# Fused layer: gated linear recurrence, retention, cross-attention and output projection

A Trainium2 kernel in Tile, and a series of changes to it. Each change is traced through the code, then its result is given.

The kernel streams weight slabs through `stp`, splits each into a high and a low `F32R` part with `split`, and multiplies them against split activations on the Tensor Engine. The tails of the recurrence, retention and attention are Python generators; `task` queues them and `poll` emits their stages between the dense matmuls, using an estimated Tensor Engine time kept in `now`. PSUM is divided into `p_acc`, `p_tr`, `p_sc` and `p_o`, and most working tiles share the 16 slots of `wk`. Results of the three branches meet in the DRAM buffer `mixT`, which the output projection reads. Tile supplies the semaphores and slots, and the start-up part holds Activation, DVE and Pool to code order through `manual_schedule`.

## The inputs

The reference program's inputs, by name, type and shape:

~~~text
x_prompt: float32 [1, 2048, 1024]
x_sample: float32 [1, 64, 1024]
mem_prompt: float32 [1, 256, 1024]
state_hgrn: float32 [1, 1, 8, 128, 128]
state_ret: float32 [1, 1, 4, 64, 128]
cache_mem_k: float32 [1, 1, 256, 4, 128]
cache_mem_v: float32 [1, 1, 256, 4, 128]
norm_g: float32 [1, 1024]
w_in: float32 [1, 1024, 6656]
lb_logits: float32 [2, 1024]
hg_norm_g: float32 [1, 1024]
rt_norm_g: float32 [1, 512]
mem_norm_g: float32 [1, 1024]
w_mem_k: float32 [1, 1024, 512]
w_mem_v: float32 [1, 1024, 512]
w_out: float32 [1, 2048, 1024]
final_norm_g: float32 [1024]
~~~

## The kernel

This version passes the check below. Parts that the changes do not touch are left out, as marked.

~~~python
from contextlib import ExitStack
import concourse.bass as bass
import concourse.tile as tile
from concourse import mybir
from concourse._compat import with_exitstack
F32 = mybir.dt.float32
F32R = mybir.dt.float32r
U8 = mybir.dt.uint8
AF = mybir.ActivationFunctionType
ALU = mybir.AluOpType
AX = mybir.AxisListType
PSUM = bass.MemoryType.PSUM
P = 128
D = 1024
KT = 8
SEQ = 2048
DEC = 64
NTOK = SEQ + DEC
PAST = 1024
NMEM = 256
SUB = 16
EPS = 1e-6
HQ, HF, HI, HG = 0, 1024, 2048, 3072
RQ, RK, RV, RG = 4096, 4352, 4608, 5120
XQ, XG = 5632, 6144
GROUPS = [
# ... lines 27 to 29 left out
E_OFF = [0, 128, 224, 288]
HP = 250
D_PR = 1.5
# ... lines 33 to 38 left out
N_WARM = 12
# ... lines 40 to 42 left out
D_ST = 4.5
# ... lines 44 to 55 left out
def layer_kernel(ctx: ExitStack, tc: tile.TileContext, io: dict):
    nc = tc.nc
    V, S, G, T = nc.vector, nc.scalar, nc.gpsimd, nc.tensor
# ... lines 59 to 63 left out
    const = ctx.enter_context(tc.tile_pool(name="const", bufs=1))
    wk = ctx.enter_context(tc.tile_pool(name="wk", bufs=16))
    sm = ctx.enter_context(tc.tile_pool(name="sm", bufs=3))
    p_acc = ctx.enter_context(tc.tile_pool(name="p_acc", bufs=3, space=PSUM))
    p_tr = ctx.enter_context(tc.tile_pool(name="p_tr", bufs=2, space=PSUM))
    p_sc = ctx.enter_context(tc.tile_pool(name="p_sc", bufs=1, space=PSUM))
    p_o = ctx.enter_context(tc.tile_pool(name="p_o", bufs=2, space=PSUM))
    ph1 = ctx.enter_context(ExitStack())
    vpool = ph1.enter_context(tc.tile_pool(name="vpool", bufs=9))
    qep = ph1.enter_context(tc.tile_pool(name="qep", bufs=1))
    stt_p = ph1.enter_context(tc.tile_pool(name="stt_p", bufs=5))
    hpool = ph1.enter_context(tc.tile_pool(name="hpool", bufs=1))
    wpool = ph1.enter_context(tc.tile_pool(name="wpool", bufs=6))
    stp = ph1.enter_context(tc.tile_pool(name="stp", bufs=3))
    now = [0.0]
    pend = []
    def pe(us):
        now[0] += us
    def task(cls, gen, delay):
        prev = last.get(cls)
        t = {"t": now[0] + delay, "gen": gen, "prev": prev, "stage": 0}
        last[cls] = t
        pend.append(t)
    last = {}
    def eligible(t):
        p = t["prev"]
        return p is None or p["stage"] < 0 or p["stage"] > t["stage"]
    def poll(force=False):
        while pend:
            ok = [t for t in pend if eligible(t)]
            t = min(ok, key=lambda t: t["t"])
            if t["t"] > now[0]:
                if not force:
                    return
                now[0] = t["t"]
            with tc.high_priority(offset=HP):
                d = next(t["gen"], None)
            if d is None:
                pend.remove(t)
                t["stage"] = -1
                t["prev"] = None
            else:
                t["stage"] += 1
                t["t"] = now[0] + d
    def store(dst, src, delay=D_ST):
        def g():
            dma(dst, src)
            return
            yield
        task(None, g(), delay)
# ... lines 114 to 117 left out
    def w_fetch(now_=0):
        while wpos["dma"] < min(len(wsrc), wpos["split"] + max(now_, wpos["ahead"])):
            i = wpos["dma"]
            wst[i] = stp.tile([P, 1024], F32, tag="st", name="wst")
            dma(wst[i], wsrc[i][0])
            wpos["dma"] += 1
    def w_pump():
        while wpos["split"] < len(wsrc):
            i = wpos["split"]
            n, tag = wsrc[i][1:]
            if tag == "w":
                if not wpos["credit"]:
                    break
                wpos["credit"] -= 1
                hi = wpool.tile([P, 1024], F32R, tag="whi", name="whi")
                lo = wpool.tile([P, 1024], F32R, tag="wlo", name="wlo")
            elif tag == "v":
                if tag not in allow:
                    break
                w_fetch()
                parts_ = [[vpool.tile([P, 512], F32R, tag="v", name="v") for _ in range(2)] for _ in range(2)]
                st = wst.pop(i)
                for k in range(2):
                    split(parts_[0][k], parts_[1][k], st[:, k * 512:(k + 1) * 512])
                wt[i] = parts_
                wpos["split"] += 1
                w_fetch()
                continue
            else:
                if tag not in allow:
                    break
                if not allow[tag]:
                    allow[tag] += [allow_alloc(tag), 0]
                (hi_, lo_), j = allow[tag]
                allow[tag][1] += 1
                hi, lo = hi_[:, j * 1024:(j + 1) * 1024], lo_[:, j * 1024:(j + 1) * 1024]
            w_fetch(1)
            split(hi, lo, wst.pop(i))
            wt[i] = (hi.rearrange("p (k n) -> p k n", n=n), lo.rearrange("p (k n) -> p k n", n=n))
            wpos["split"] += 1
            w_fetch()
    def allow_alloc(tag):
        return [t.rearrange("p k n -> p (k n)") for t in h_tile(tag)]
    wnext = [0]
    def w_get(n):
        i = wnext[0]
        wnext[0] += n
        return list(range(i, i + n))
    def w_rel():
        wpos["credit"] += 1
        w_pump()
    cols = const.tile([P, 44], F32, name="cols")
    dma(cols, io["cols"])
    cst = const.tile([P, 396], F32, name="cst")
# ... lines 172 to 175 left out
    mask = const.tile([P, 512], U8, name="mask")
    ones = const.tile([P, P], F32, name="ones")
    G.memset(ones, 1.0)
    nhalf = const.tile([P, 4], F32, name="nhalf")
    G.memset(nhalf, -0.5)
    a_buf = []
    for i in range(2):
        a = const.tile([P, 512], F32, name=f"abuf{i}")
        V.memset(a, 0.0)
        a_buf.append(a)
    r2 = const.tile([P, 2, 256], F32, name="r2")
    G.memset(r2, 0.0)
    scb = p_sc.tile([P, 512], F32, name="scb")
    V.memset(scb, 0.0)
    warm = p_o.tile([P, 512], F32, tag="ob", name="warm")
    for _ in range(N_WARM):
        T.matmul(warm[:, 0:P], ones, ones, start=True, stop=True)
    s_prompt = [const.tile([P, P], F32, name=f"sp{h}") for h in range(8)]
    def slot(dt=F32):
        return wk.tile([P, 512], dt, tag="s", name="s")
    def small(n, tag):
        return sm.tile([P, n], F32, tag=tag, name=tag, bufs=2 if n == 32 else 3)
    def acc():
        return p_acc.tile([P, 512], F32, tag="acc", name="acc")
    def trp():
        return p_tr.tile([P, 512], F32, tag="tr", name="tr")
    def obank():
        return p_o.tile([P, 512], F32, tag="ob", name="ob")
    def rsqrt_small(out, in_, n, scale, eps):
        G.tensor_scalar(out=out, in0=in_, scalar1=scale, scalar2=eps, op0=ALU.mult, op1=ALU.add)
        G.tensor_tensor(out=out, in0=out, in1=nhalf[0:out.shape[0], 0:n], op=ALU.pow)
    def split(hi, lo, src):
        S.copy(hi, src)
        V.tensor_tensor(out=lo, in0=src, in1=hi.bitcast(F32), op=ALU.subtract)
    def gemm_col(wi, ht, nt, rel=False, ps=None):
        w = wt[wi]
        ps = ps or acc()
# ... lines 213 to 237 left out
    def fold(dst, ps):
        t = slot()
        S.copy(t[0:DEC], ps[DEC:P])
        V.tensor_tensor(out=dst, in0=ps[0:DEC], in1=t[0:DEC], op=ALU.add)
    def gemm_tok(ws, ht, o, L, rel=False):
        ps = acc()
        n = 0
# ... lines 245 to 266 left out
    def stats_g(chunks, c0, gap):
        for i, src in enumerate(chunks):
            L = src.shape[0]
# ... lines 270 to 279 left out
    def prep_load(xT, v=False):
        nt = xT.shape[1]
        per = 512 // nt if nt < 512 else 1
        out = []
        for k0 in range(0, KT, per):
            st = vpool.tile([P, 512], F32, tag="v", name="xv") if v else slot()
            st = st[:, 0:per * nt].rearrange("p (k n) -> p k n", k=per)
            dma(st, xT[k0 * 128:(k0 + per) * 128].rearrange("(k p) n -> p k n", p=P))
            out += [st[:, j, :] for j in range(per)]
        return out
    def rs_tok(tots, lens, c0):
        rsp = trp()
        o = 0
        for i, L in enumerate(lens):
            for j, tot in enumerate(tots):
                T.matmul(rsp[0:L, i:i + 1], tot[:, o:o + L], ones[:, 0:1], start=(j == 0), stop=(j == len(tots) - 1))
                pe(0.107)
            o += L
        rs_fin(rsp, len(lens), c0)
    def rs_fin(rsp, n, c0):
        rs = rsall[:, c0:c0 + n]
        V.tensor_scalar(out=rs, in0=rsp[:, 0:n], scalar1=1.0 / D, scalar2=EPS, op0=ALU.mult, op1=ALU.add)
        G.tensor_tensor(out=rs, in0=rs, in1=nhalf[:, 0:n], op=ALU.pow)
    def rs_diag(lens, c0):
        dg = slot()
        o = 0
        for i, L in enumerate(lens):
            V.tensor_scalar(out=dg[0:L, o:o + L], in0=ident[0:L, 0:L], scalar1=rsall[0:L, c0 + i:c0 + i + 1], scalar2=None, op0=ALU.mult)
            o += L
        return dg
    def rs_bcast(dg, lens):
        bcp = trp()
        o = 0
        for i, L in enumerate(lens):
            T.matmul(bcp[:, o:o + L], ones[0:L, :], dg[0:L, o:o + L], start=True, stop=True)
            pe(0.213)
            o += L
        bcs = slot()
        S.copy(bcs[:, 0:o], bcp[:, 0:o])
        return bcs
    def h_split(ht, sts, bcs, nt):
        for kk in range(KT + 1):
            if kk < KT:
                st = sts[kk]
                V.scalar_tensor_tensor(out=st, in0=st, scalar=ng[:, kk:kk + 1], in1=bcs[:, 0:nt], op0=ALU.mult, op1=ALU.mult)
                S.copy(ht[0][:, kk, 0:nt], st)
            if kk:
                V.tensor_tensor(out=ht[1][:, kk - 1, 0:nt], in0=sts[kk - 1], in1=ht[0][:, kk - 1, 0:nt].bitcast(F32), op=ALU.subtract)
            if kk == KT and nt == 320:
                S.copy(hstk[0][:, :, DEC:P], ht[1][:, :, 256:320].bitcast(F32))
            yield kk
    def prep_h(ht, lens, c0, xT, sts, tot, delay, gap, done):
        if sts is None:
            while not rsdone.issuperset(range(c0, c0 + len(lens))):
# ... lines 334 to 345 left out
    def h_tile(tag):
        return [hpool.tile([P, KT, n], F32R, tag=f"{tag}{i}", name=f"h{tag}{i}") for i, n in enumerate({"a": (512, 512), "b": (640, 576)}[tag])]
    hstk = []
    def x_chunks(t0_, nt):
        out = []
        o = 0
        while o < nt:
            t = t0_ + o
            if t < SEQ:
                out.append(io["x_prompt"][0, t:t + 128, :])
                o += 128
            else:
                out.append(io["x_sample"][0])
                o += DEC
        return out
    def subchunks(tok0, nt):
        out = []
        o = 0
        while o < nt:
            L = 128 if tok0 + o < SEQ else DEC
            out.append((o, L))
            o += L
        return out
    def gate_from(ps, nt):
        gs = slot()
        with tc.high_priority(offset=HP):
            S.activation(gs[:, 0:nt], ps[:, 0:nt], AF.Tanh, scale=0.5)
            V.scalar_tensor_tensor(out=gs[:, 0:nt], in0=gs[:, 0:nt], scalar=1.0, in1=ps[:, 0:nt], op0=ALU.add, op1=ALU.mult)
        return gs
    def bc(ap, shape):
        return ap.to_broadcast(shape)
    abi = [0]
    def hgrn_gemm(h, wf, wq, wg, ht, tok0, nt, vt, rel):
# ... lines 379 to 387 left out
        F = slot()
        Gt = slot()
        K = tf
# ... lines 391 to 410 left out
        M = sm.tile([P, 4, 36], F32, tag="M", name="M", bufs=2)[:, 0:nch, :]
# ... lines 412 to 418 left out
        Wd = small(4, "Wd")
        V.tensor_tensor(out=Wd[:, 0:nch], in0=Te[:, :, 0], in1=M[:, :, 8], op=ALU.mult)
        V.tensor_tensor(out=K[:, 0:ntp], in0=K[:, 0:ntp], in1=Gt[:, 0:ntp], op=ALU.mult)
        k4 = K[:, 0:ntp].rearrange("p (c e t w) -> p c e t w", e=4, t=2, w=SUB)
        V.tensor_tensor(out=k4[:, :, :, 1, :], in0=k4[:, :, :, 1, :],
                        in1=bc(rT[:, :, 1:8:2].rearrange("p c (e o) -> p c e o", o=1), [P, nch, 4, SUB]), op=ALU.mult)
        kch = Gt
        V.tensor_tensor(
            out=kch[:, 0:ntp].rearrange("p (c e w) -> p c e w", e=4, w=32),
            in0=K[:, 0:ntp].rearrange("p (c e w) -> p c e w", e=4, w=32),
            in1=bc(M[:, :, 8:36:9].rearrange("p c (e o) -> p c e o", o=1), [P, nch, 4, 32]), op=ALU.mult)
        poll()
        psq = gemm_col(wq, ht, nt, rel)
        Q = slot()
        S.activation(Q[:, 0:nt], psq[:, 0:nt], AF.Tanh, scale=0.5)
        V.scalar_tensor_tensor(out=Q[:, 0:nt], in0=Q[:, 0:nt], scalar=1.0, in1=psq[:, 0:nt], op0=ALU.add, op1=ALU.mult)
        if ntp > nt:
            G.memset(Q[:, nt:ntp], 0.0)
        V.tensor_tensor(out=Q[:, 0:ntp], in0=Q[:, 0:ntp], in1=F[:, 0:ntp], op=ALU.mult)
        Qe = qep.tile([P, 4, 320], F32, tag="Qe", name="Qe")
        q4 = Q[:, 0:ntp].rearrange("p (c a w) -> p c a w", a=8, w=SUB)
        for e in range(4):
            na = 8 - 2 * e
            V.tensor_tensor(
                out=Qe[:, 0:nch, E_OFF[e]:E_OFF[e] + na * SUB].rearrange("p c (a w) -> p c a w", w=SUB),
                in0=q4[:, :, 2 * e:8, :],
                in1=bc(M[:, :, 9 * e + 2 * e:9 * e + 8].rearrange("p c (a o) -> p c a o", o=1), [P, nch, na, SUB]), op=ALU.mult)
        qst = F
        c_from = 1 if tok0 == 0 else 0
        V.tensor_tensor(
            out=qst[:, 0:ntp].rearrange("p (c w) -> p c w", w=128)[:, c_from:, :],
            in0=Qe[:, c_from:nch, 0:128], in1=bc(Te[:, c_from:, 0:1], [P, nch - c_from, 128]), op=ALU.mult)
        poll()
        psg = gemm_col(wg, ht, nt, rel)
        gs = gate_from(psg, nt)
        task("hg", hgrn_tail(h, tok0, nt, vt, K, kch, Qe, qst, gs, Wd), max(0.5, t_f + D_HG0 - now[0]))
        poll()
    def hgrn_tail(h, tok0, nt, vt, K, kch, Qe, qst, gs, Wd):
        subs = subchunks(tok0, nt)
        nch = len(subs)
        ntp = nch * 128
        trk = trp()
        for c in range(nch):
            T.transpose(trk[:, c * 128:(c + 1) * 128], kch[:, c * 128:(c + 1) * 128], ident)
            pe(0.107)
        kT = slot()
        S.copy(kT[:, 0:ntp], trk[:, 0:ntp])
        for c in range(nch):
            for e in range(4):
                T.matmul(scb[32 * e:32 * e + 32, c * 128 + 32 * e:(c + 1) * 128], K[:, c * 128 + 32 * e:c * 128 + 32 * e + 32],
                         Qe[:, c, E_OFF[e]:E_OFF[e] + 128 - 32 * e], start=True, stop=True, tile_position=(0, 32 * e))
                pe((128 - 32 * e) / 600.0)
        A = a_buf[abi[0] % 2]
        abi[0] += 1
        V.copy_predicated(out=A[:, 0:ntp], mask=mask[:, 0:ntp], data=scb[:, 0:ntp])
        yield D_HG1
        db = obank()
        for c in range(nch):
            T.matmul(db[:, c * 128:(c + 1) * 128], kT[:, c * 128:(c + 1) * 128], vt[c], start=True, stop=True)
            pe(0.213)
        st = []
        for c, (o, L) in enumerate(subs):
            if tok0 + o == 0:
                prev = None
            elif L == DEC:
                prev = stt_p.tile([P, P], F32, tag="S", name="Ss")
                dma(prev, io["state_hgrn"][0, 0, h])
            elif c == 0:
                prev = stt_p.tile([P, P], F32, tag="S", name="Sc")
                G.tensor_copy(prev, s_prompt[h])
            else:
                prev = st[-1][1]
            if L == 128 and (c == nch - 1 or tok0 + o + 128 == SEQ):
                nxt = s_prompt[h]
            else:
                nxt = stt_p.tile([P, P], F32, tag="S", name="Sn")
            st.append((prev, nxt))
            d = db[:, c * 128:(c + 1) * 128]
            if prev is None:
                V.tensor_copy(nxt, d)
            else:
                V.scalar_tensor_tensor(out=nxt, in0=prev, scalar=Wd[:, c:c + 1], in1=d, op0=ALU.mult, op1=ALU.add)
            if L == DEC:
                store(io["o_shg_s"][0, 0, h], nxt, 2.0)
            elif tok0 + o + 128 == SEQ:
                store(io["o_shg_p"][0, 0, h], nxt, 2.0)
        yield D_HG2
        ob = obank()
        for c in range(nch):
            first = st[c][0] is None
            T.matmul(ob[:, c * 128:(c + 1) * 128], A[:, c * 128:(c + 1) * 128], vt[c], start=True, stop=first)
            pe(0.213)
            if not first:
                T.matmul(ob[:, c * 128:(c + 1) * 128], qst[:, c * 128:(c + 1) * 128], st[c][0], start=False, stop=True)
                pe(0.213)
        ss = small(4, "ss4")
        on = kT
        for c in range(nch):
            S.activation(on[:, c * 128:(c + 1) * 128], ob[:, c * 128:(c + 1) * 128], AF.Square, accum_out=ss[:, c:c + 1])
        rs = small(4, "rs4")
        rsqrt_small(rs[:, 0:nch], ss[:, 0:nch], nch, 1.0 / 128, 4 * EPS)
        V.tensor_tensor(
            out=on[:, 0:ntp].rearrange("p (c w) -> p c w", w=128),
            in0=ob[:, 0:ntp].rearrange("p (c w) -> p c w", w=128),
            in1=bc(rs[:, 0:nch].rearrange("p (c o) -> p c o", o=1), [P, nch, 128]), op=ALU.mult)
        yield D_HG3
        tro = trp()
        for c in range(nch):
            T.transpose(tro[:, c * 128:(c + 1) * 128], on[:, c * 128:(c + 1) * 128], ident)
            pe(0.107)
        V.scalar_tensor_tensor(out=gs[:, 0:nt], in0=tro[:, 0:nt], scalar=hgg[:, h:h + 1], in1=gs[:, 0:nt], op0=ALU.mult, op1=ALU.mult)
        store(mixT[h * 128:(h + 1) * 128, tok0:tok0 + nt], gs[:, 0:nt])
    def retention(ws, ht, tok0, nt, vt, R, dtab, last_tile):
        for c, (o, L) in enumerate(subchunks(tok0, nt)):
            t = tok0 + o
            ti = t // 128
            ct_ = sm.tile([P, 96], F32, tag="cs", name="cs", bufs=2)
            dma(ct_[0:L], io["rope"][ti, 0:L])
            cosb = ct_[0:L, 0:32].rearrange("p (a b) -> p a b", a=1)
            nsin = ct_[0:L, 32:64].rearrange("p (a b) -> p a b", a=1)
            sinb = ct_[0:L, 64:96].rearrange("p (a b) -> p a b", a=1)
            ps = gemm_tok(ws, ht, o, L, last_tile and o + L == nt)
            if L == DEC:
                pf = slot()
                fold(pf[0:L], ps)
                ps = pf
            r = slot()
            tmp = slot()
            V.tensor_tensor(out=r[0:L].rearrange("p (a b) -> p a b", b=32), in0=ps[0:L].rearrange("p (a b) -> p a b", b=32),
                            in1=bc(cosb, [L, 16, 32]), op=ALU.mult)
            pv = ps[0:L].rearrange("p (a t b) -> p a t b", t=2, b=32)
            tv = tmp[0:L].rearrange("p (a t b) -> p a t b", t=2, b=32)
            V.tensor_tensor(out=tv[:, :, 0, :], in0=pv[:, :, 1, :], in1=bc(nsin, [L, 8, 32]), op=ALU.mult)
            V.tensor_tensor(out=tv[:, :, 1, :], in0=pv[:, :, 0, :], in1=bc(sinb, [L, 8, 32]), op=ALU.mult)
            V.tensor_tensor(out=r[0:L], in0=r[0:L], in1=tmp[0:L], op=ALU.add)
            kd = slot()
            V.tensor_tensor(out=kd[0:L, 0:256].rearrange("p (h d) -> p h d", h=4), in0=r[0:L, 256:512].rearrange("p (h d) -> p h d", h=4),
                            in1=bc(kdec[L][0:L].rearrange("p (h o) -> p h o", o=1), [L, 4, 64]), op=ALU.mult)
            task("rt", retention_tail(t, L, vt[c], r, kd, R[0 if L == 128 else 1], dtab), D_RT0)
            poll()
    def retention_tail(t, L, v, r, kd, R, dtab):
        first = t == 0
        sample = L == DEC
        tr = trp()
        for j in range(4):
            T.transpose(tr[:, j * 128:j * 128 + L], r[0:L, j * 128:(j + 1) * 128], ident[0:L, 0:L])
            pe(0.107)
        trv = tr.rearrange("p (j l) -> p j l", j=4)
        q2 = q2b[(t // 128) % 2]
        S.copy(q2[0:64, :, 0:L], trv[0:64, 0:2, 0:L])
        S.copy(q2[64:128, :, 128:128 + L], trv[64:128, 0:2, 0:L])
        kq = slot()
        kqv = kq.rearrange("p (a b) -> p a b", a=4)
        S.copy(kqv[:, 0:2, 0:L], trv[:, 2:4, 0:L])
        if not first:
            V.tensor_tensor(out=kqv[:, 2:4, 0:L], in0=trv[:, 0:2, 0:L], in1=qdec[:, :, 0:L], op=ALU.mult)
        yield D_RT1
        for p in range(2):
            if sample:
                for hh in range(2):
                    T.matmul(scb[0:L, p * 256 + hh * 128:p * 256 + hh * 128 + L], kqv[:, p, 0:L], q2[:, p, hh * 128:hh * 128 + L], start=True, stop=True)
            else:
                T.matmul(scb[:, p * 256:(p + 1) * 256], kqv[:, p, :], q2[:, p, :], start=True, stop=True)
            pe(0.426)
        sd = slot()
        sdv = sd.rearrange("p (a b) -> p a b", a=4)
        V.tensor_tensor(out=sdv[0:L, :, 0:L], in0=scb.rearrange("p (a b) -> p a b", a=4)[0:L, :, 0:L],
                        in1=dtab.rearrange("p (a b) -> p a b", a=4)[0:L, :, 0:L], op=ALU.mult)
        db = obank()
        dv = db[:, 0:256].rearrange("p (a b) -> p a b", a=2)
        for h in range(4):
            p, hh = h // 2, h % 2
            T.matmul(dv[64 * hh:64 * hh + 64, p, :], kd[0:L, h * 64:(h + 1) * 64], v[0:L, h * 128:(h + 1) * 128], start=True, stop=True)
            pe(0.213)
        yield D_RT2
        ob = obank()
        for p in range(2):
            if not first:
                T.matmul(ob[0:L, p * 256:(p + 1) * 256], kqv[:, 2 + p, 0:L], R[:, p, :], start=True, stop=False)
                pe(0.426)
            for hh in range(2):
                h = 2 * p + hh
                T.matmul(ob[0:L, h * 128:(h + 1) * 128], sdv[0:L, h, 0:L], v[0:L, h * 128:(h + 1) * 128], start=first, stop=first or hh == 1)
                pe(0.213)
        for hh in range(2):
            sl = slice(64 * hh, 64 * hh + 64)
            if first:
                V.tensor_copy(R[sl, :, 128 * hh:128 * hh + 128], dv[sl])
            else:
                for p in range(2):
                    blk = R[sl, p, 128 * hh:128 * hh + 128]
                    V.scalar_tensor_tensor(out=blk, in0=blk, scalar=gcol[L][sl, p:p + 1], in1=dv[sl, p, :], op0=ALU.mult, op1=ALU.add)
        if sample or t + 128 == SEQ:
            dst = io["o_srt_s"] if sample else io["o_srt_p"]
            for h in range(4):
                p, hh = h // 2, h % 2
                store(dst[0, 0, h], R[64 * hh:64 * hh + 64, p, 128 * hh:128 * hh + 128], 2.0)
        mu = small(4, "mu")
        V.tensor_reduce(out=mu[0:L], in_=ob[0:L].rearrange("p (a b) -> p a b", a=4), axis=AX.X, op=ALU.add)
        V.tensor_scalar(out=mu[0:L], in0=mu[0:L], scalar1=1.0 / 128, scalar2=None, op0=ALU.mult)
        cc = slot()
        ccv = cc[0:L].rearrange("p (a b) -> p a b", a=4)
        V.tensor_tensor(out=ccv, in0=ob[0:L].rearrange("p (a b) -> p a b", a=4),
                        in1=bc(mu[0:L].rearrange("p (a o) -> p a o", o=1), [L, 4, 128]), op=ALU.subtract)
        ss = small(4, "ss4")
        junk = slot()
        for h in range(4):
            S.activation(junk[0:L, h * 128:(h + 1) * 128], cc[0:L, h * 128:(h + 1) * 128], AF.Square, accum_out=ss[0:L, h:h + 1])
        rs = small(4, "rs4")
        rsqrt_small(rs[0:L], ss[0:L], 4, 1.0 / 128, EPS)
        V.tensor_tensor(out=ccv, in0=ccv, in1=bc(rs[0:L].rearrange("p (a o) -> p a o", o=1), [L, 4, 128]), op=ALU.mult)
        gr = slot()
        grv = gr.rearrange("p (a b) -> p a b", a=4)[:, :, 0:L]
        blk = mixT[1024:1536, t:t + L].rearrange("(a p) l -> p a l", p=P)
        dma(grv, blk)
        yield D_RT3
        tro = trp()
        for h in range(4):
            T.transpose(tro[:, h * 128:h * 128 + L], cc[0:L, h * 128:(h + 1) * 128], ident[0:L, 0:L])
            pe(0.107)
        V.tensor_tensor(out=grv, in0=grv, in1=tro.rearrange("p (a b) -> p a b", a=4)[:, :, 0:L], op=ALU.mult)
        store(blk, grv)
    def kv_fetch(ktsrc, vsrc):
        kr = slot()
        dma(kr[:, 0:256], ktsrc)
        dma(kr[:, 256:512].rearrange("p (m d) -> p m d", m=2), vsrc.rearrange("(m p) d -> p m d", p=P))
        return kr
    def kv_split(kr):
        kt = slot(F32R)
        split(kt[:, 0:256], kt[:, 256:512], kr[:, 0:256])
        vv = slot(F32R)
        split(vv[:, 0:256], vv[:, 256:512], kr[:, 256:512])
        return kt, vv
    SC = 128.0 ** -0.5
    def attention(h, wq, wg, ht, tok0, nt, kv_p, kv_s, rel):
        psq = gemm_col(wq, ht, nt, rel)
        qh = slot(F32R)
        ql = slot(F32R)
        with tc.high_priority(offset=HP):
            split(qh[:, 0:nt], ql[:, 0:nt], psq[:, 0:nt])
        sh = {}
        task("xa", att_tail(h, tok0, nt, kv_p, kv_s, qh, ql, sh), D_XA0)
        poll()
        psg = gemm_col(wg, ht, nt, rel)
        sh["gs"] = gate_from(psg, nt)
        poll()
    def att_tail(h, tok0, nt, kv_p, kv_s, qh, ql, sh):
        subs = subchunks(tok0, nt)
        pes = []
        i = 0
        while i < len(subs):
            pr = subs[i:i + 2]
            if len(pr) == 2 and pr[1][1] != pr[0][1]:
                pr = pr[:1]
            L = pr[0][1]
            n = len(pr)
            kt, _ = kv_s if L == DEC else kv_p
            sb = obank()
            for j, (o, _) in enumerate(pr):
                k = 0
                for a, b in ((qh, 0), (ql, 0), (qh, 256)):
                    T.matmul(sb[0:L, j * 256:(j + 1) * 256], a[:, o:o + L], kt[:, b:b + 256], start=(k == 0), stop=(k == 2))
                    pe(0.107)
                    k += 1
            nm = small(2, "nm")
# ... lines 684 to 728 left out
    q2b = [const.tile([P, 2, 256], F32, name=f"q2b{i}") for i in range(2)]
# ... lines 730 to 733 left out
    def h_get(gi, i):
        while not hdone[gi, i][0]:
            pe(0.1)
            poll()
        return hmap[gi, i]
    def prep_tile(gi, i, gap, sts=None, tot=None, delay=0):
# ... lines 740 to 745 left out
        else:
            ht = [b_[:, :, 256:256 + nt] for b_ in hmap["b"]]
            hstk.append(hmap["b"][0][:, :, 512:640])
        done = [False]
        g = prep_h(ht, [L for _, L in subchunks(tok0, nt)], tok0 // 128, io["xT"][:, tok0:tok0 + nt], sts, tot, delay, gap, done)
        task(None, g, 0)
        hmap[gi, i] = ht
        hdone[gi, i] = done
    rsall = const.tile([P, 20], F32, name="rsall")
    t0 = const.tile([P, 8], F32, name="t0")
    V.tensor_tensor(out=t0, in0=cols[:, 0:8], in1=cols[:, 8:16], op=ALU.subtract)
    S.activation(t0, t0, AF.Tanh, scale=0.5)
    ca = const.tile([P, 8], F32, name="ca")
    cb = const.tile([P, 8], F32, name="cb")
    cnb = const.tile([P, 8], F32, name="cnb")
    hgg = const.tile([P, 12], F32, name="hgg")
    V.tensor_scalar(out=ca, in0=t0, scalar1=0.25, scalar2=0.75, op0=ALU.mult, op1=ALU.add)
    V.tensor_scalar(out=cb, in0=t0, scalar1=-0.25, scalar2=0.25, op0=ALU.mult, op1=ALU.add)
    V.tensor_scalar(out=cnb, in0=t0, scalar1=0.25, scalar2=-0.25, op0=ALU.mult, op1=ALU.add)
    V.tensor_scalar(out=hgg, in0=cols[:, 16:28], scalar1=0.5, scalar2=None, op0=ALU.mult)
    ng = cols[:, 28:36]
    mg = cols[:, 36:44]
    mh = h_tile("b")
    wsrc += [(io["w_mk_t"][h], 128, "w") for h in range(4)]
    wsrc += [(io["w_mv_t"][i], 512, "w") for i in range(4)]
    for _ in GROUPS:
        wsrc += [(io["w_in_t"][RG // 128 + i], 128, "w") for i in range(4)]
        wsrc += [(io["w_in_t"][c // 128 + i], 512, "w") for c in (RV, RQ) for i in range(4)]
        for hb in range(2):
            wsrc += [(io["w_in_t"][(HI + hb * 512) // 128 + i], 512, "w") for i in range(4)]
            wsrc += [(io["w_in_t"][c // 128 + h], 128, "w") for h in range(4 * hb, 4 * hb + 4) for c in (HF, HQ, HG)]
        wsrc += [(io["w_in_t"][c // 128 + h], 128, "w") for h in range(4) for c in (XQ, XG)]
    n_in = len(wsrc)
    worder = [(0, i, "w") for i in range(4)] + [(0, i, "a") for i in range(4, 8)] + [(1, 0, "w")]
    worder += [(1, i, "b") for i in range(1, 5)] + [(1, 5, "w"), (1, 6, "v"), (1, 7, "v")]
    wsrc += [(io["w_out_t"][half, i], 512, tag) for half, i, tag in worder]
    start = ExitStack()
    start.enter_context(tc.manual_schedule(engines={mybir.EngineType.Activation, mybir.EngineType.DVE, mybir.EngineType.Pool}))
    def w_one():
        wpos["credit"] += 1
        w_pump()
    def add_tree(sqs, pairs):
        for a, b in pairs:
            V.tensor_tensor(out=sqs[a], in0=sqs[a], in1=sqs[b], op=ALU.add)
    def square(src, dst=None):
        dst = dst if dst is not None else slot()
        S.activation(dst, src, AF.Square)
        return dst
    def rs_sum(rsp, tots, n):
        for i in range(n):
            for j, tot in enumerate(tots):
                T.matmul(rsp[:, i:i + 1], tot[:, i * 128:(i + 1) * 128], ones[:, 0:1], start=(j == 0), stop=(j == len(tots) - 1))
                pe(0.107)
    wpos["ahead"] = 0
    w_fetch(1)
    mem = []
    for k0 in range(0, KT, 2):
        st = slot()
        dma(st.rearrange("p (k n) -> p k n", k=2), io["memT"][k0 * 128:(k0 + 2) * 128].rearrange("(k p) n -> p k n", p=P))
        mem.append(st)
    w_fetch(3)
    xs0 = []
    def x0_load(k):
        x = slot()
        dma(x, io["xT"][k * 128:(k + 1) * 128, 0:512])
        xs0.append(x)
    for k in range(4):
        x0_load(k)
    wpos["ahead"] = 3
    w_one()
    for k in range(4, KT):
        x0_load(k)
    dma(cst, io["cst"])
    for k in range(KT):
        x, g = mem[k // 2][:, k % 2 * 256:(k % 2 + 1) * 256], mg[:, k:k + 1]
        hi, lo = mh[0][:, k, 0:NMEM], mh[1][:, k, 0:NMEM]
        S.activation(hi, x, AF.Copy, scale=g)
        V.scalar_tensor_tensor(out=lo, in0=x, scalar=g, in1=hi.bitcast(F32), op0=ALU.mult, op1=ALU.subtract)
    mks = [obank(), obank()]
    def mk(h):
        gemm_col(w_get(1)[0], mh, NMEM, False, mks[h // 2][:, h % 2 * 256:(h % 2 + 1) * 256])
    w_one()
    mk(0)
    w_one()
    mk(1)
    mk2 = w_get(1)[0]
    sqs = [square(x) for x in xs0[0:4]]
    add_tree(sqs, ((0, 1), (2, 3), (0, 2)))
    w_one()
    sqs += [square(x) for x in xs0[4:8]]
    add_tree(sqs, ((4, 5), (0, 4), (6, 7), (0, 6)))
    gemm_col(mk2, mh, NMEM, False, mks[1][:, 0:256])
    gemm_col(w_get(1)[0], mh, NMEM, False, mks[1][:, 256:512])
    rsp = trp()
    rs_sum(rsp, sqs[0:1], 4)
    w_one()
    for st in mem:
        square(st, st)
    add_tree(mem, ((0, 1),))
    rs_fin(rsp, 4, 0)
    add_tree(mem, ((2, 3),))
    w_one()
    ws = w_get(4)
    mps = [acc(), scb]
    def mv(i):
        w = wt[ws[i]]
        for m in range(2):
            for j in range(2):
                kk = 2 * i + j
                for a, b in ((0, 0), (0, 1), (1, 0)):
                    T.matmul(mps[m], mh[b][:, kk, m * 128:(m + 1) * 128], w[a][:, j, :], start=(kk == 0 and a + b == 0), stop=(kk == 7 and a == 1))
                    pe(512 / 2400.0)
    mv(0)
    dg0 = rs_diag([128] * 4, 0)
    add_tree(mem, ((0, 2),))
    w_one()
    bc0 = rs_bcast(dg0, [128] * 4)
    xs1 = []
    for k in range(KT):
        x = vpool.tile([P, 512], F32, tag="v", name="x1")
        dma(x, io["xT"][k * 128:(k + 1) * 128, 512:1024])
        xs1.append(x)
    mv(1)
    rsm = trp()
    rs_sum(rsm, [mem[0][:, 0:256], mem[0][:, 256:512]], 2)
    mv(2)
    h0 = h_tile("a")
    hmap[0, 0], hdone[0, 0] = h0, [True]
    sq1 = []
    for kk in h_split(h0, xs0, bc0, 512):
        if kk in (0, 2, 4):
            w_one()
        if kk == 0:
            mv(3)
        if kk == 3:
            rs_fin(rsm, 2, 17)
        if kk:
            sq1.append(square(xs1[kk - 1]))
    for m in range(2):
        kv = slot()
        S.activation(kv, mps[m], AF.Copy, scale=rsall[:, 17 + m:18 + m])
        store(mvd[m * 128:(m + 1) * 128, :], kv)
        store(io["o_mv"][0, 0, m * 128:(m + 1) * 128].rearrange("m h d -> m (h d)"), kv)
    add_tree(sq1, ((0, 1), (2, 3), (0, 2), (4, 5), (0, 4), (6, 7), (0, 6)))
    w_one()
    w_one()
    prep_tile(0, 1, D_HS0, xs1, sq1[0:1], D_PQ1)
    start.close()
    w_rel()
    w_rel()
    def mk_fin():
# ... lines 897 to 900 left out
        for h in range(0, 4, 2):
            kv = slot()
            V.tensor_tensor(out=kv.rearrange("p (a n) -> p a n", a=2), in0=mks[h // 2].rearrange("p (a n) -> p a n", a=2),
                            in1=bc(mbc[:, 0:NMEM].rearrange("p (a n) -> p a n", a=1), [P, 2, NMEM]), op=ALU.mult)
            for j in range(2):
                store(mkd[h + j], kv[:, j * 256:(j + 1) * 256])
# ... lines 907 to 910 left out
        V.tensor_copy(mask, maskf)
    task(None, mk_fin(), 0)
    raw0 = []
    def mix_fetch(o, L, early):
        out = []
        for q in range(0, 4, 1 if early else 2):
            if early:
                m = vpool.tile([P, 512], F32, tag="v", name="mv").rearrange("p (k l) -> p k l", k=4)
                n = 1
            else:
                m = stp.tile([P, 1024], F32, tag="st", name="mst").rearrange("p (k l) -> p k l", k=8)
                n = 2
            dma(m[:, :, 0:L], mixT[q * 512:(q + n) * 512, o:o + L].rearrange("(k p) l -> p k l", p=P))
            out += [m[:, 4 * j:4 * j + 4, 0:L] for j in range(n)]
        return out
    order = list(range(0, SEQ - P, P)) + [SEQ, SEQ - P]
    def y_load(o, raw):
        L = 128 if o < SEQ else DEC
# ... lines 929 to 931 left out
        else:
            xq = qep.tile([P, 4, 320], F32, tag="Qe", name="xq").rearrange("p a b -> p (a b)")
            x = [xq[:, 0:512], xq[:, 512:1024]]
        m = []
        for mv in raw:
            hi = slot(F32R).rearrange("p (k l) -> p k l", k=4)
            if L == DEC:
                split(hi[:, :, 0:L], hi[:, :, L:P], mv)
                m.append((hi, hi))
# ... lines 941 to 947 left out
    for gi, tiles in enumerate(GROUPS):
        hts = [h_get(gi, 0)]
        def v_group(c0):
            ws = w_get(4)
            out = []
            for (tok0, nt), ht in zip(tiles, hts):
                vs = []
                for o, L in subchunks(tok0, nt):
                    ps = gemm_tok(ws, ht, o, L, tok0 + o + L == tiles[-1][0] + tiles[-1][1])
                    v = vpool.tile([P, 512], F32, tag="v", name="v")
# ... lines 958 to 1004 left out
        def kv_pre(h):
            krs[h] = [kv_fetch(mkd[h], mvd[:, h * 128:(h + 1) * 128])]
            if gi == 1:
                krs[h].append(kv_fetch(io["ckT"][h], io["cache_mem_v"][0, 0, :, h, :]))
# ... lines 1009 to 1027 left out
        def hg_half(hb):
            vts = v_group(HI + hb * 512)
            for h in range(4 * hb, 4 * hb + 4):
                wf, wq, wg = w_get(3)
                if h == 7:
                    kv_pre(0)
                for (tok0, nt), ht, vt in zip(tiles, hts, vts):
                    hgrn_gemm(h, wf, wq, wg, ht, tok0, nt, [v[:, (h % 4) * 128:(h % 4 + 1) * 128] for v in vt], (tok0, nt) == tiles[-1])
# ... lines 1036 to 1053 left out
    for i in range(2):
        dma(fg[i], io["final_norm_g"][i * 512:(i + 1) * 512].partition_broadcast(P))
    def y_half(mx, x, ss, L, half):
        ps = acc()
        n = 0
# ... lines 1059 to 1074 left out
    for i_, o in enumerate(order):
        L = 128 if o < SEQ else DEC
# ... lines 1077 to 1091 left out
_INS = ["x_prompt", "x_sample", "mem_prompt", "state_hgrn", "state_ret", "cache_mem_v",
        "final_norm_g"]
_OUTS = [
# ... lines 1095 to 1103 left out
def _consts():
# ... lines 1105 to 1125 left out
    mask = np.tile((j <= i[None]).astype(np.float32), (1, 4))
# ... lines 1127 to 1133 left out
    def col_slabs(w):
        return w.reshape(8, 128, -1, 128).transpose(2, 1, 0, 3).reshape(-1, 128, 1024)
    def tok_slabs(w):
        k = w.shape[0] // 256
        return w.reshape(k, 2, 128, 512).transpose(0, 2, 1, 3).reshape(k, 128, 1024)
# ... lines 1139 to 1156 left out
def kernel(**inputs):
# ... lines 1158 to 1166 left out
    for name, a in arrays.items():
        io[name] = nc.dram_tensor(name, a.shape, mybir.dt.from_np(a.dtype), kind="ExternalInput").ap()
    for name, shape in _OUTS:
        io[name] = nc.dram_tensor(name, shape, F32, kind="ExternalOutput").ap()
# ... lines 1171 to 1177 left out
~~~

## The check

Each version is built for the chip and then run in the instruction-level simulator with its race detector on. The run must end, and the outputs must be finite and agree with the reference within bounds. A version can fail by a data race (a PSUM bank conflict among them), a semaphore race, a deadlock, NaN or inf, wrong values, a read of memory that it has not written, or a refusal by the build. The simulator fills memory that was never written with NaN and refuses most reads of bytes that still belong to an earlier tile. Tile gives a tile its slot at its first write; tiles of one tag take their slots in the order in which the code first writes them, while other ready work may be reordered; a deadlock over slots is found when the kernel is built.

## Change 1, to the kernel above

This one passes the check and is taken as given; a later change starts from it.

~~~diff
--- before.py
+++ after.py
@@ -554,7 +554,7 @@
             kd = slot()
             V.tensor_tensor(out=kd[0:L, 0:256].rearrange("p (h d) -> p h d", h=4), in0=r[0:L, 256:512].rearrange("p (h d) -> p h d", h=4),
                             in1=bc(kdec[L][0:L].rearrange("p (h o) -> p h o", o=1), [L, 4, 64]), op=ALU.mult)
-            task("rt", retention_tail(t, L, vt[c], r, kd, R[0 if L == 128 else 1], dtab), D_RT0)
+            task("rt", retention_tail(t, L, vt[c], r, kd, R[0 if L == 128 else 1], dtab), D_RT0 if L == 128 else D_RT0 + 2.0)
             poll()
     def retention_tail(t, L, v, r, kd, R, dtab):
         first = t == 0
@@ -565,25 +565,24 @@
             pe(0.107)
         trv = tr.rearrange("p (j l) -> p j l", j=4)
         q2 = q2b[(t // 128) % 2]
-        S.copy(q2[0:64, :, 0:L], trv[0:64, 0:2, 0:L])
-        S.copy(q2[64:128, :, 128:128 + L], trv[64:128, 0:2, 0:L])
+        S.copy(q2[:, :, 0:L], trv[:, 0:2, 0:L])
         kq = slot()
         kqv = kq.rearrange("p (a b) -> p a b", a=4)
         S.copy(kqv[:, 0:2, 0:L], trv[:, 2:4, 0:L])
         if not first:
             V.tensor_tensor(out=kqv[:, 2:4, 0:L], in0=trv[:, 0:2, 0:L], in1=qdec[:, :, 0:L], op=ALU.mult)
         yield D_RT1
+        sc2 = (scb, obank())
         for p in range(2):
-            if sample:
-                for hh in range(2):
-                    T.matmul(scb[0:L, p * 256 + hh * 128:p * 256 + hh * 128 + L], kqv[:, p, 0:L], q2[:, p, hh * 128:hh * 128 + L], start=True, stop=True)
-            else:
-                T.matmul(scb[:, p * 256:(p + 1) * 256], kqv[:, p, :], q2[:, p, :], start=True, stop=True)
-            pe(0.426)
+            for hh in range(2):
+                sl = slice(64 * hh, 64 * hh + 64)
+                T.matmul(sc2[hh][0:L, p * 128:p * 128 + L], kqv[sl, p, 0:L], q2[sl, p, 0:L], start=True, stop=True)
+            pe(0.3)
         sd = slot()
         sdv = sd.rearrange("p (a b) -> p a b", a=4)
-        V.tensor_tensor(out=sdv[0:L, :, 0:L], in0=scb.rearrange("p (a b) -> p a b", a=4)[0:L, :, 0:L],
-                        in1=dtab.rearrange("p (a b) -> p a b", a=4)[0:L, :, 0:L], op=ALU.mult)
+        for hh in range(2):
+            V.tensor_tensor(out=sdv[0:L, hh:4:2, 0:L], in0=sc2[hh].rearrange("p (a b) -> p a b", a=4)[0:L, 0:2, 0:L],
+                            in1=dtab.rearrange("p (a b) -> p a b", a=4)[0:L, hh:4:2, 0:L], op=ALU.mult)
         db = obank()
         dv = db[:, 0:256].rearrange("p (a b) -> p a b", a=2)
         for h in range(4):
~~~

## Change 2, to the kernel above

~~~diff
--- before.py
+++ after.py
@@ -784,6 +784,21 @@
     def w_one():
         wpos["credit"] += 1
         w_pump()
+    held = []
+    def w_hi():
+        i = wpos["split"] + len(held)
+        hi = wpool.tile([P, 1024], F32R, tag="whi", name="whi")
+        lo = wpool.tile([P, 1024], F32R, tag="wlo", name="wlo")
+        st = wst.pop(i)
+        S.copy(hi, st)
+        held.append((i, hi, lo, st))
+    def w_lo():
+        i, hi, lo, st = held.pop(0)
+        V.tensor_tensor(out=lo, in0=st, in1=hi.bitcast(F32), op=ALU.subtract)
+        n = wsrc[i][1]
+        wt[i] = (hi.rearrange("p (k n) -> p k n", n=n), lo.rearrange("p (k n) -> p k n", n=n))
+        wpos["split"] += 1
+        w_fetch()
     def add_tree(sqs, pairs):
         for a, b in pairs:
             V.tensor_tensor(out=sqs[a], in0=sqs[a], in1=sqs[b], op=ALU.add)
@@ -859,6 +874,7 @@
     dg0 = rs_diag([128] * 4, 0)
     add_tree(mem, ((0, 2),))
     w_one()
+    w_hi()
     bc0 = rs_bcast(dg0, [128] * 4)
     xs1 = []
     for k in range(KT):
@@ -874,9 +890,11 @@
     sq1 = []
     for kk in h_split(h0, xs0, bc0, 512):
         if kk in (0, 2, 4):
-            w_one()
+            w_lo()
         if kk == 0:
             mv(3)
+        if kk in (0, 2):
+            w_hi()
         if kk == 3:
             rs_fin(rsm, 2, 17)
         if kk:
~~~

It replaces three start-up `w_one()` calls with `w_hi` and `w_lo`, which issue the high copy of a weight slab ahead of its low subtraction. Two things are to be checked: whether `wpos["split"]`, `held` and `wst` name the same fetched slab in both halves, and whether each `whi`, `wlo` and `st` slot taken early is freed by work that precedes it in the manual schedule.

Each `w_one()` adds one credit and splits one slab, so the seven calls ahead of the first `w_hi()` cover slabs 0 to 6 and leave `wpos["split"]` at 7. `wpos["ahead"]` is 3, so slabs 7, 8 and 9 are in `wst`. A `w_lo()` stands between any two `w_hi()` calls, so `held` is empty at each and `i` is 7, 8, 9. `w_lo` pops that same tuple, fills `wt[i]`, advances `split` and fetches 10, 11, 12. No `w_pump` runs between the halves, and `wt[7]` is set before `mv(3)` reads it. Both halves name one slab.

With `bufs=6`, `whi` and `wlo` of slabs 7, 8 and 9 need slabs 1, 2 and 3 released. Their readers, `mk(1)` and the two `gemm_col` calls into `mks[1]`, stand earlier and need only earlier copies. An `st` slot (`bufs=3`) is returned by the subtraction in `w_lo`, just ahead of the `w_fetch()` that wants it. Every wait points backwards in code order, and the arithmetic per slab is unchanged.

Verdict: it passes the check.

Result: the version passed the check.

## Change 3, on top of change 2

This one passes the check and is taken as given; a later change starts from it.

~~~diff
--- before.py
+++ after.py
@@ -554,7 +554,7 @@
             kd = slot()
             V.tensor_tensor(out=kd[0:L, 0:256].rearrange("p (h d) -> p h d", h=4), in0=r[0:L, 256:512].rearrange("p (h d) -> p h d", h=4),
                             in1=bc(kdec[L][0:L].rearrange("p (h o) -> p h o", o=1), [L, 4, 64]), op=ALU.mult)
-            task("rt", retention_tail(t, L, vt[c], r, kd, R[0 if L == 128 else 1], dtab), D_RT0)
+            task("rt", retention_tail(t, L, vt[c], r, kd, R[0 if L == 128 else 1], dtab), D_RT0 if L == 128 else D_RT0 + 2.0)
             poll()
     def retention_tail(t, L, v, r, kd, R, dtab):
         first = t == 0
@@ -565,25 +565,24 @@
             pe(0.107)
         trv = tr.rearrange("p (j l) -> p j l", j=4)
         q2 = q2b[(t // 128) % 2]
-        S.copy(q2[0:64, :, 0:L], trv[0:64, 0:2, 0:L])
-        S.copy(q2[64:128, :, 128:128 + L], trv[64:128, 0:2, 0:L])
+        S.copy(q2[:, :, 0:L], trv[:, 0:2, 0:L])
         kq = slot()
         kqv = kq.rearrange("p (a b) -> p a b", a=4)
         S.copy(kqv[:, 0:2, 0:L], trv[:, 2:4, 0:L])
         if not first:
             V.tensor_tensor(out=kqv[:, 2:4, 0:L], in0=trv[:, 0:2, 0:L], in1=qdec[:, :, 0:L], op=ALU.mult)
         yield D_RT1
+        sc2 = (scb, obank())
         for p in range(2):
-            if sample:
-                for hh in range(2):
-                    T.matmul(scb[0:L, p * 256 + hh * 128:p * 256 + hh * 128 + L], kqv[:, p, 0:L], q2[:, p, hh * 128:hh * 128 + L], start=True, stop=True)
-            else:
-                T.matmul(scb[:, p * 256:(p + 1) * 256], kqv[:, p, :], q2[:, p, :], start=True, stop=True)
-            pe(0.426)
+            for hh in range(2):
+                sl = slice(64 * hh, 64 * hh + 64)
+                T.matmul(sc2[hh][0:L, p * 128:p * 128 + L], kqv[sl, p, 0:L], q2[sl, p, 0:L], start=True, stop=True)
+            pe(0.3)
         sd = slot()
         sdv = sd.rearrange("p (a b) -> p a b", a=4)
-        V.tensor_tensor(out=sdv[0:L, :, 0:L], in0=scb.rearrange("p (a b) -> p a b", a=4)[0:L, :, 0:L],
-                        in1=dtab.rearrange("p (a b) -> p a b", a=4)[0:L, :, 0:L], op=ALU.mult)
+        for hh in range(2):
+            V.tensor_tensor(out=sdv[0:L, hh:4:2, 0:L], in0=sc2[hh].rearrange("p (a b) -> p a b", a=4)[0:L, 0:2, 0:L],
+                            in1=dtab.rearrange("p (a b) -> p a b", a=4)[0:L, hh:4:2, 0:L], op=ALU.mult)
         db = obank()
         dv = db[:, 0:256].rearrange("p (a b) -> p a b", a=2)
         for h in range(4):
@@ -591,14 +590,16 @@
             T.matmul(dv[64 * hh:64 * hh + 64, p, :], kd[0:L, h * 64:(h + 1) * 64], v[0:L, h * 128:(h + 1) * 128], start=True, stop=True)
             pe(0.213)
         yield D_RT2
-        ob = obank()
+        ob2 = (obank(), trp())
         for p in range(2):
             if not first:
-                T.matmul(ob[0:L, p * 256:(p + 1) * 256], kqv[:, 2 + p, 0:L], R[:, p, :], start=True, stop=False)
-                pe(0.426)
+                for hh in range(2):
+                    sl = slice(0, P) if sample else slice(64 * hh, 64 * hh + 64)
+                    T.matmul(ob2[hh][0:L, p * 128:(p + 1) * 128], kqv[sl, 2 + p, 0:L], R[sl, p, 128 * hh:128 * hh + 128], start=True, stop=False)
+                pe(0.3)
             for hh in range(2):
                 h = 2 * p + hh
-                T.matmul(ob[0:L, h * 128:(h + 1) * 128], sdv[0:L, h, 0:L], v[0:L, h * 128:(h + 1) * 128], start=first, stop=first or hh == 1)
+                T.matmul(ob2[hh][0:L, p * 128:(p + 1) * 128], sdv[0:L, h, 0:L], v[0:L, h * 128:(h + 1) * 128], start=first, stop=True)
                 pe(0.213)
         for hh in range(2):
             sl = slice(64 * hh, 64 * hh + 64)
@@ -614,12 +615,14 @@
                 p, hh = h // 2, h % 2
                 store(dst[0, 0, h], R[64 * hh:64 * hh + 64, p, 128 * hh:128 * hh + 128], 2.0)
         mu = small(4, "mu")
-        V.tensor_reduce(out=mu[0:L], in_=ob[0:L].rearrange("p (a b) -> p a b", a=4), axis=AX.X, op=ALU.add)
+        for hh in range(2):
+            V.tensor_reduce(out=mu[0:L, hh:4:2], in_=ob2[hh][0:L, 0:256].rearrange("p (a b) -> p a b", a=2), axis=AX.X, op=ALU.add)
         V.tensor_scalar(out=mu[0:L], in0=mu[0:L], scalar1=1.0 / 128, scalar2=None, op0=ALU.mult)
         cc = slot()
         ccv = cc[0:L].rearrange("p (a b) -> p a b", a=4)
-        V.tensor_tensor(out=ccv, in0=ob[0:L].rearrange("p (a b) -> p a b", a=4),
-                        in1=bc(mu[0:L].rearrange("p (a o) -> p a o", o=1), [L, 4, 128]), op=ALU.subtract)
+        for hh in range(2):
+            V.tensor_tensor(out=ccv[:, hh:4:2, :], in0=ob2[hh][0:L, 0:256].rearrange("p (a b) -> p a b", a=2),
+                            in1=bc(mu[0:L, hh:4:2].rearrange("p (a o) -> p a o", o=1), [L, 2, 128]), op=ALU.subtract)
         ss = small(4, "ss4")
         junk = slot()
         for h in range(4):
~~~

## Change 4, on top of change 3

~~~diff
--- before.py
+++ after.py
@@ -594,7 +594,7 @@
         for p in range(2):
             if not first:
                 for hh in range(2):
-                    sl = slice(0, P) if sample else slice(64 * hh, 64 * hh + 64)
+                    sl = slice(64 * hh, 64 * hh + 64)
                     T.matmul(ob2[hh][0:L, p * 128:(p + 1) * 128], kqv[sl, 2 + p, 0:L], R[sl, p, 128 * hh:128 * hh + 128], start=True, stop=False)
                 pe(0.3)
             for hh in range(2):
~~~

It makes the sample chunk's state matmul contract over the head's own 64 partitions, as the prompt chunks already do. Two things are to be checked: whether the matmul on `kqv[64:128]` and the one on `sdv[0:L]` with `L` of 64 are kept from writing the bank of `ob2[1]` at the same time, and whether the 64 rows in `sl` hold all that head's state in `R`.

For the sample chunk `L` is `DEC`, 64. With `hh` = 1 the state matmul's stationary operand is `kqv[sl, 2 + p, 0:L]` on partitions 64 to 127: a 64x64 tile at row 64, writing partitions 0 to 63 of `ob2[1]`. The score matmul for that head has `sdv[0:L, h, 0:L]` on partitions 0 to 63: a 64x64 tile at row 0, writing the same partitions and the same 128 columns. Between the two stands only the `hh` = 0 matmul into `ob2[0]`, and no wait.

The Trainium skill's PSUM page says that different row tiles cannot access one bank at the same time and that software must keep them apart. Its TensorE page has such tiles start about 4 ns apart, so issue order does not separate these two writes. In prompt chunks `sdv` spans 128 rows, which is another tiling mode.

The state update writes `R[sl, p, 128 * hh:128 * hh + 128]` on the same 64 rows, so `sl` holds that head's whole state. The second place holds. The first is an unordered pair of writes to the bank of `ob2[1]`, a collision on a chip too.

Verdict: it fails with a data race.

Result: the version failed with a data race.

~~~text
PsumBankConflict: PSUM bank conflict (core 0): PE WRITE(tr_8373) and the earlier PE WRITE(tr_8373) both use PSUM bank 3, partitions 0-31, and nothing orders them: the earlier instruction is PE instruction #4604 and engine PE is only synchronized with PE instructions through #4580. PSUM collision: two Tensor Engine matmuls from different row tiles (stationary operands at SBUF partitions 64 and 0, tiling mode 64x64) write the same PSUM bank quadrant (partitions 0-63 and 0-63) without ordering. The PE array runs different row tiles of one tiling mode concurrently; on trn2 this is NRT error 1004 (PSUM_COLLISION) at 4 or more fp32 columns per matmul and silently wrong sums at 1-2 columns. Order the two with a semaphore wait, or put them on different banks. (neuron-cc's scheduler fences such pairs, in a pass concourse does not run; Tile serializes the accesses to each PSUM bank.)
[cut]
~~~

## Change 5, on top of change 1

~~~diff
--- before.py
+++ after.py
@@ -554,7 +554,7 @@
             kd = slot()
             V.tensor_tensor(out=kd[0:L, 0:256].rearrange("p (h d) -> p h d", h=4), in0=r[0:L, 256:512].rearrange("p (h d) -> p h d", h=4),
                             in1=bc(kdec[L][0:L].rearrange("p (h o) -> p h o", o=1), [L, 4, 64]), op=ALU.mult)
-            task("rt", retention_tail(t, L, vt[c], r, kd, R[0 if L == 128 else 1], dtab), D_RT0 if L == 128 else D_RT0 + 2.0)
+            task("rt", retention_tail(t, L, vt[c], r, kd, R[0 if L == 128 else 1], dtab), D_RT0)
             poll()
     def retention_tail(t, L, v, r, kd, R, dtab):
         first = t == 0
@@ -565,7 +565,8 @@
             pe(0.107)
         trv = tr.rearrange("p (j l) -> p j l", j=4)
         q2 = q2b[(t // 128) % 2]
-        S.copy(q2[:, :, 0:L], trv[:, 0:2, 0:L])
+        S.copy(q2[0:64, :, 0:L], trv[0:64, 0:2, 0:L])
+        S.copy(q2[64:128, :, 128:128 + L], trv[64:128, 0:2, 0:L])
         kq = slot()
         kqv = kq.rearrange("p (a b) -> p a b", a=4)
         S.copy(kqv[:, 0:2, 0:L], trv[:, 2:4, 0:L])
~~~

It restores the two half-partition copies into `q2`, the second at column offset 128, and gives the sample chunk the common delay `D_RT0`. Two things are to be checked: whether `q2[64:128, p, 0:L]`, read by the `hh` = 1 score matmul, holds the current chunk's queries, and whether the `obank()` tiles still get slots in write order when the sample task runs earlier.

`q2` is a `[P, 2, 256]` buffer, now written in two pieces: `S.copy(q2[0:64, :, 0:L], trv[0:64, 0:2, 0:L])` and `S.copy(q2[64:128, :, 128:128 + L], trv[64:128, 0:2, 0:L])`. The score matmul still reads `q2[sl, p, 0:L]`. For `hh` = 0 that is partitions 0 to 63, columns from 0, which the first copy filled. For `hh` = 1 it is partitions 64 to 127, columns `0:L`, while the second copy filled columns from 128 on. `L` is at most 128, so the two ranges share no column. This chunk's queries leave `tr` by these copies and the `qdec` product alone, so `sc2[1]` is not built from them. The kernel above contracts that block of `q2` without any copy into it and passes, so the lines left out must zero it, and the scores come out finite but wrong.

In the tail the `p_o` requests run `sc2`, `db`, `ob`. The extra tile's matmuls and its multiply need no later `p_o` tile, so it gives its slot back for the tiles that follow. The delay decides when the task runs and cannot change which columns are read.

Heads 1 and 3 therefore put wrong scores into `sdv[0:L, hh:4:2, 0:L]`, in prompt and sample chunks alike. They pass through `ob` into `mixT`, while `R`, built from `kd` and `v`, stays right.

Verdict: it gives wrong values.

Result: the version gave wrong values.

~~~text
output 0 (1, 2048, 1024): relative error 3.801e-01 (under 2e-2 is asked for); farthest at (0, 997, 964): -4.953877925872803 for 2.58949613571167
output 1 (1, 64, 1024): relative error 1.163e-01 (under 2e-2 is asked for); farthest at (0, 63, 206): -2.684325695037842 for -0.615251362323761
output 2 (1, 1, 8, 128, 128): relative error 8.086e-07 (under 2e-2 is asked for); farthest at (0, 0, 2, 86, 61): -0.587807834148407 for -0.5878106951713562
output 3 (1, 1, 4, 64, 128): relative error 6.409e-07 (under 2e-2 is asked for); farthest at (0, 0, 3, 11, 121): -1.0566731691360474 for -1.0566767454147339
output 4 (1, 1, 256, 4, 128): relative error 4.376e-07 (under 2e-2 is asked for); farthest at (0, 0, 54, 1, 83): -9.04897689819336 for -9.048966407775879
[cut]
~~~

## Change 6, to the kernel above

~~~diff
--- before.py
+++ after.py
@@ -565,8 +565,7 @@
             pe(0.107)
         trv = tr.rearrange("p (j l) -> p j l", j=4)
         q2 = q2b[(t // 128) % 2]
-        S.copy(q2[0:64, :, 0:L], trv[0:64, 0:2, 0:L])
-        S.copy(q2[64:128, :, 128:128 + L], trv[64:128, 0:2, 0:L])
+        S.copy(q2[:, :, 0:L], trv[:, 0:2, 0:L])
         kq = slot()
         kqv = kq.rearrange("p (a b) -> p a b", a=4)
         S.copy(kqv[:, 0:2, 0:L], trv[:, 2:4, 0:L])
~~~

It replaces the two half-partition copies into `q2` with one copy of all partitions to columns `0:L`, leaving the score matmuls as they are. Two things are to be checked: whether columns `128:128 + L` of `q2` hold the second head's queries when the matmuls read them, and whether columns `0:L` are zero on the partitions that do not belong to the first head.

The prompt score matmul is `T.matmul(scb[:, p * 256:(p + 1) * 256], kqv[:, p, :], q2[:, p, :], start=True, stop=True)`: it contracts all 128 partitions, two heads of 64, against 256 columns. Columns 0 to 127 of the result are meant for head `2 * p` and columns 128 to 255 for head `2 * p + 1`. The one copy left, `S.copy(q2[:, :, 0:L], trv[:, 0:2, 0:L])`, writes nothing past column `L`. This chunk's transposed queries come from `tr` of this tail, and no other line moves them to columns `128:128 + L`. The second head's scores are therefore not made from its queries.

In columns `0:L` the copy fills partitions 64 to 127 with head `2 * p + 1`, where the former layout kept them apart. The contraction over 128 rows then gives the sum of both heads' query-key products in place of the first head's alone. The `sample` branch reads the same buffer over all rows and fails alike.

`sd` multiplies these scores by `dtab` and feeds `ob`, `cc` and `mixT`, so every head's retention output is wrong. `R` comes from `kd` and `v` and is untouched.

Verdict: it gives wrong values.

Result: the version gave wrong values.

~~~text
output 0 (1, 2048, 1024): relative error 4.771e-01 (under 2e-2 is asked for); farthest at (0, 506, 355): -5.960118293762207 for 2.513587236404419
output 1 (1, 64, 1024): relative error 1.904e-01 (under 2e-2 is asked for); farthest at (0, 60, 280): 3.4348866939544678 for 0.039767831563949585
output 2 (1, 1, 8, 128, 128): relative error 8.086e-07 (under 2e-2 is asked for); farthest at (0, 0, 2, 86, 61): -0.587807834148407 for -0.5878106951713562
output 3 (1, 1, 4, 64, 128): relative error 6.409e-07 (under 2e-2 is asked for); farthest at (0, 0, 3, 11, 121): -1.0566731691360474 for -1.0566767454147339
output 4 (1, 1, 256, 4, 128): relative error 4.376e-07 (under 2e-2 is asked for); farthest at (0, 0, 54, 1, 83): -9.04897689819336 for -9.048966407775879
[cut]
~~~

## Change 7, to the kernel above

~~~diff
--- before.py
+++ after.py
@@ -473,8 +473,8 @@
         V.copy_predicated(out=A[:, 0:ntp], mask=mask[:, 0:ntp], data=scb[:, 0:ntp])
         yield D_HG1
         db = obank()
-        for c in range(nch):
-            T.matmul(db[:, c * 128:(c + 1) * 128], kT[:, c * 128:(c + 1) * 128], vt[c], start=True, stop=True)
+        for c, (o, L) in enumerate(subs):
+            T.matmul(db[:, c * 128:(c + 1) * 128], kT[0:L, c * 128:(c + 1) * 128], vt[c][0:L], start=True, stop=True)
             pe(0.213)
         st = []
         for c, (o, L) in enumerate(subs):
@@ -504,12 +504,12 @@
                 store(io["o_shg_p"][0, 0, h], nxt, 2.0)
         yield D_HG2
         ob = obank()
-        for c in range(nch):
+        for c, (o, L) in enumerate(subs):
             first = st[c][0] is None
-            T.matmul(ob[:, c * 128:(c + 1) * 128], A[:, c * 128:(c + 1) * 128], vt[c], start=True, stop=first)
+            T.matmul(ob[0:L, c * 128:(c + 1) * 128], A[0:L, c * 128:c * 128 + L], vt[c][0:L], start=True, stop=first)
             pe(0.213)
             if not first:
-                T.matmul(ob[:, c * 128:(c + 1) * 128], qst[:, c * 128:(c + 1) * 128], st[c][0], start=False, stop=True)
+                T.matmul(ob[0:L, c * 128:(c + 1) * 128], qst[:, c * 128:c * 128 + L], st[c][0], start=False, stop=True)
                 pe(0.213)
         ss = small(4, "ss4")
         on = kT
~~~

It limits the state-update and output matmuls of `hgrn_tail` to each chunk's `L` token rows, so for the sample chunk the state update and the `A` matmul contract over 64 partitions, and both output matmuls write 64. Two things are to be checked: whether every partition of `ob` read by the `AF.Square` activations and the `rs` multiply has been written, and whether the rows of `kT`, `A` and `vt[c]` no longer contracted contributed nothing.

For the sample chunk `L` is 64, so both output matmuls write `ob[0:L, c * 128:(c + 1) * 128]`, partitions 0 to 63 of that column block. `ob` is a fresh `obank()` tile in one of two rotating slots of `p_o`, and no other line of `hgrn_tail` writes it. The next reader is unchanged: `S.activation(on[:, c * 128:(c + 1) * 128], ob[:, c * 128:(c + 1) * 128], AF.Square, accum_out=ss[:, c:c + 1])` takes all 128 partitions, and the `rs` multiply reads `ob[:, 0:ntp]` after it. Partitions 64 to 127 of the sample block were never written in this tile, so their bytes still belong to the slot's earlier tile.

In `A`, `V.copy_predicated` fills only where the mask `j <= i` holds over a buffer set to zero, so rows from 64 on contribute nothing to columns below 64. Whatever the dropped rows of `kT` and `vt[c]` held, the read of `ob` stays broken.

The simulator refuses that read. A chip would square whatever is left there; if finite, it ends in columns of `tro` past `nt`, which `gs` does not use.

Verdict: it reads memory that it has not written, or goes out of bounds.

Result: the version read memory that it had not written, or went out of bounds.

~~~text
RuntimeError: Attempt to read data for psum tensor ob_9102 (id: 351) accessed memory that's potentially conflicting with
  - ob_8767 (line 203, id: 338)
~~~
